# A change to a kernel

A Trainium2 kernel in raw Bass. Each change is traced through the code before it is run; then its result is given, and at the end why.

## The inputs

From the reference program:

~~~python
D_MODEL = 1024
BATCH = 1
SEQ = 1024
DEPTH = 2
CHUNK = 64
N_META = 16
N_A_LAYERS = DEPTH // 2
N_B_LAYERS = DEPTH - N_A_LAYERS
GDN_HEADS = 8
GDN_HEAD_DIM = 128
GDN_WIDTH = GDN_HEADS * GDN_HEAD_DIM
CONV_WIDTH = 4
SB_HEADS = 16
SB_HEAD_DIM = 64
SB_WIDTH = SB_HEADS * SB_HEAD_DIM
SB_BLOCK = 128
D_FF = -(-(8 * D_MODEL) // (3 * 256)) * 256
GDN_IN_COLS = 4 * GDN_WIDTH + 2 * GDN_HEADS
EPS = 1e-6
kernel_name = "yoco_gdn_stickbreaking_hybrid"
_drawn_inputs = setup_inputs
def setup_inputs(seed: int = 0) -> dict:
    key = jax.random.key(seed)
    ks = jax.random.split(key, 20)
    f32 = jnp.float32
    dense = lambda k, shape, fan_in: jax.random.normal(k, shape, f32) * (fan_in ** -0.5)
    gain = lambda k, shape: 1.0 + 0.02 * jax.random.normal(k, shape, f32)
    dt = jnp.exp(jax.random.uniform(ks[5], (N_A_LAYERS, GDN_HEADS), f32, math.log(1e-3), math.log(1e-1)))
    return {
        "x": jax.random.normal(ks[0], (BATCH, SEQ, D_MODEL), f32),
        "meta_tokens": jax.random.normal(ks[1], (N_META, D_MODEL), f32),
        "gdn_norm_g": gain(ks[2], (N_A_LAYERS, D_MODEL)),
        "gdn_w_in": dense(ks[3], (N_A_LAYERS, D_MODEL, GDN_IN_COLS), D_MODEL),
        "gdn_conv_w": dense(ks[4], (N_A_LAYERS, CONV_WIDTH, 3 * GDN_WIDTH), CONV_WIDTH),
        "gdn_a_log": jnp.log(jax.random.uniform(ks[6], (N_A_LAYERS, GDN_HEADS), f32, 1.0, 16.0)),
        "gdn_dt_bias": dt + jnp.log(-jnp.expm1(-dt)),
        "gdn_onorm_g": gain(ks[7], (N_A_LAYERS, GDN_HEAD_DIM)),
        "gdn_w_out": dense(ks[8], (N_A_LAYERS, GDN_WIDTH, D_MODEL), GDN_WIDTH),
        "kv_norm_g": gain(ks[9], (D_MODEL,)),
        "w_kv": dense(ks[10], (D_MODEL, 2 * SB_WIDTH), D_MODEL),
        "sb_norm_g": gain(ks[11], (N_B_LAYERS, D_MODEL)),
        "sb_w_q": dense(ks[12], (N_B_LAYERS, D_MODEL, SB_WIDTH), D_MODEL),
        "sb_w_o": dense(ks[13], (N_B_LAYERS, SB_WIDTH, D_MODEL), SB_WIDTH),
        "ffn_norm_g": gain(ks[14], (DEPTH, D_MODEL)),
        "ffn_w_gate_up": dense(ks[15], (DEPTH, D_MODEL, 2 * D_FF), D_MODEL),
        "ffn_w_down": dense(ks[16], (DEPTH, D_FF, D_MODEL), D_FF),
        "final_norm_g": gain(ks[17], (D_MODEL,)),
    }
def setup_inputs(seed=0):
    import zlib
    import numpy as np
    out = dict(_drawn_inputs(seed))
    spreads = {}
    factors = {'gdn_onorm_g': 4.438,
     'kv_norm_g': 5.395,
     'sb_norm_g': 8.0,
     'ffn_norm_g': 3.021,
     'final_norm_g': 2.872}
    for name, (base, spread) in spreads.items():
        noise = np.random.default_rng([zlib.crc32(name.encode()), seed]).standard_normal(out[name].shape)
        drawn = base * np.exp(spread * noise) if base else spread * noise
        out[name] = __import__('jax').numpy.asarray(drawn.astype(out[name].dtype))
    for name, factor in factors.items():
        out[name] = (out[name] * factor).astype(out[name].dtype)
    return out
~~~

## The kernel

This version passes the check below. Parts that the changes do not touch are left out, as marked.

~~~python
import concourse.bass as bass
from concourse import mybir
from contextlib import ExitStack
F32 = mybir.dt.float32
F32R = mybir.dt.float32r
BF16 = mybir.dt.bfloat16
ALU = mybir.AluOpType
ACT = mybir.ActivationFunctionType
D = 1024
KT = D // 128
SEQ = 1024
META = 16
L = SEQ + META
# ... lines 14 to 19 left out
GW = HG * C
LEVELS = 7
BELOW = [(2, 4, 26, 2), (4, 8, 13, 4), (8, 16, 6, 8), (16, 32, 3, 16), (32, 40, 2, 32)]
WIDTH = [52, 52, 48, 48, 64]
TXW = 2 * C + 256
NEG = -1e30
LOG_EXP = "natural_log_exp_and_others"
QB = SEQ // 128
PAIRS = 8
ALL_CH = [(0, 348), (348, 346), (694, 346)]
# ... lines 30 to 35 stand in the diff
        self.job0 = prev.job0 + prev.jobs if prev else 0
        self.mm0 = prev.mm0 + prev.mm if prev else 0
        self.mm = (jobs if mm_jobs is None else mm_jobs) * self.nch
        self.slot0 = [prev.slot0[s] + prev.used(s) for s in range(6)] if prev else [0] * 6
    def used(self, s):
        return len(range(s, self.jobs, self.ring)) if s < self.ring else 0
P_IN = Phase(32, 4, ALL_CH, None)
P_GO = Phase(8, 4, ALL_CH, P_IN)
P_F0 = Phase(6 * FG, 6, ALL_CH, P_GO, 4 * FG)
P_KV = Phase(16, 4, ALL_CH, P_F0)
P_Q = Phase(8, 4, SEQ_CH, P_KV)
P_O = Phase(8, 4, SEQ_CH, P_Q)
P_F1 = Phase(6 * FG, 6, SEQ_CH, P_O, 4 * FG)
# ... lines 49 to 51 left out
def level_blocks(b):
    full = C // (2 * b)
    rest = C - full * 2 * b
    return ([(0, full, 2 * b)] if full else []) + ([(full * 2 * b, 1, rest)] if rest else [])
# ... lines 56 to 71 left out
            n += 1
        if u in V_SLOT and j < PAIRS - 1:
            no["V", j + 1, V_SLOT[u]] = n
            n += 1
    return no
TURN_NO = turn_numbers()
def last_turn(U):
    return TURN_NO["P", U, len(TURNS[UNITS[U % NU][1]]) - 1]
def z_place(U):
    u = U % NU
# ... lines 82 to 88 stand in the diff
    ds = bass.ds
    s_in = nc.dram_tensor("s_in", (NC, 128, 32 * C), F32).ap()
    s_kh = nc.dram_tensor("s_kh", (8, 128, L), F32).ap()
    s_kl = nc.dram_tensor("s_kl", (8, 128, L), F32).ap()
    s_dv = nc.dram_tensor("s_dv", (8, 128, L), F32).ap()
    s_g = nc.dram_tensor("s_g", (NC, 8, C), F32).ap()
    s_qh = nc.dram_tensor("s_qh", (8, 128, SEQ), F32).ap()
    s_ql = nc.dram_tensor("s_ql", (8, 128, SEQ), F32).ap()
    s_in_w = s_in.rearrange("c p (t j) -> t p c j", t=32)
    w_in = gdn_w_in[0].rearrange("(k p) n -> p k n", p=128)
# ... lines 99 to 105 left out
    with ctx:
# ... lines 107 to 110 left out
        hT = keep("hT", [128, KT, L])
# ... lines 112 to 118 left out
        with ExitStack() as a:
# ... lines 120 to 140 left out
            WL45 = [over_x(f"WL{s}", [128, D], F32R) for s in (4, 5)]
            WH45 = [over_x(f"WH{s}", [128, D], F32R) for s in (4, 5)]
            gact = over_x("gact", [128, L])
            aact = over_x("aact", [128, L])
            AH = over_x("AH", [128, 2, L], F32R)
            AL = over_x("AL", [128, 2, L], F32R)
# ... lines 147 to 254 left out
        WL = [keep(f"WL{s}", [128, D], F32R) for s in range(4)] + WL45
        WH = [keep(f"WH{s}", [128, D], F32R) for s in range(4)] + WH45
        YH = keep("YH", [128, KT, L], F32R)
        YL = keep("YL", [128, KT, L], F32R)
        PS = ctx.enter_context(nc.psum_tensor("PS", [128, 8, 512], F32))
        raw_in = [sem(f"raw_in{s}") for s in range(6)]
        w_gain, w_hi, w_lo, mm_chunk, taken, d_mm, d_add = (sem(n) for n in (
            "w_gain", "w_hi", "w_lo", "mm_chunk", "taken", "d_mm", "d_add"))
        y_hi, y_lo, sq_r, acc_r, ss_r, ssln, r_r = (sem(n) for n in (
            "y_hi", "y_lo", "sq_r", "acc_r", "ss_r", "ssln", "r_r"))
# ... lines 265 to 274 left out
        gate_r, silu_g, gate_2, act_a, act_h, act_l = (sem(n) for n in (
            "gate_r", "silu_g", "gate_2", "act_a", "act_h", "act_l"))
        o_out = [sem(f"o_out{i}") for i in range(4)]
        block = ctx.enter_context(nc.Block())
        SQ0 = {P_GO: 0, P_F0: 24, P_O: 27}
        ACC0 = {P_GO: 0, P_F0: 21, P_O: 30}
        R0 = {P_GO: 0, P_F0: 3, P_O: 6}
        SQ_END, R_END = 43, 8
        Y0 = {"x": 0, P_GO: 9, P_F0: 19, P_O: 22}
# ... lines 284 to 291 left out
        def lower(t, v):
            first, step, count, width = BELOW[v]
            lead = max(0, first + width - step)
            return t[..., lead:lead + step * count].rearrange(("p (m w) -> p m w" if len(t.shape) == 2 else "p h (m w) -> p h m w"),
                                                              w=step)[..., first - lead:first - lead + width]
# ... lines 297 to 334 left out
        PLACE = {P_GO: {lc: i for i, lc in enumerate(GO_ORDER)},
# ... lines 336 to 341 left out
        def _(sp):
# ... lines 343 to 401 left out
            def plain(ph, first):
                for l in range(first, ph.jobs):
                    sp.wait_ge(mm_chunk, ph.mm0 + ph.nch * (l - 3))
                    weight(ph, l)
            def gate_up(ph, layer, s, col):
                sp.dma_start(slot3(raw[s]), w_gu[layer][:, :, ds(col, 128)]).then_inc(raw_in[s], 16)
            def down_rows(layer, s, row):
                sp.dma_start(raw[s][:, :], w_dn[layer][ds(row, 1)].rearrange("a p n -> p (a n)")).then_inc(raw_in[s], 16)
            def ffn(ph, layer, before):
                nch, DU = ph.nch, 8 * ph.nch
                d0 = 24 * FG * layer
                for s, col in ((0, 0), (1, FF), (2, 128), (3, FF + 128)):
                    sp.wait_ge(mm_chunk, before.mm0 + before.nch * (before.jobs - 3 + s))
                    gate_up(ph, layer, s, col)
                sp.wait_ge(mm_chunk, ph.mm0)
                gate_up(ph, layer, 4, 256)
                down_rows(layer, 5, 0)
                sp.wait_ge(mm_chunk, ph.mm0 + nch)
                down_rows(layer, 0, 1)
                def group(g, last):
                    for s, col in ((1, FF), (2, 128), (3, FF + 128), (4, 256)):
                        sp.wait_ge(mm_chunk, g * (4 * nch) + (ph.mm0 + nch * (s + 1) - 4 * nch))
                        if s == 4 and last:
                            down_rows(layer, 4, g * 2)
                        else:
                            gate_up(ph, layer, s, g * 256 + col)
                    sp.wait_ge(d_mm, g * DU + d0)
                    if last:
                        down_rows(layer, 5, g * 2 + 1)
                    else:
                        down_rows(layer, 5, g * 2)
                        down_rows(layer, 0, g * 2 + 1)
                with sp.Fori(1, FG - 1) as g:
                    group(g, False)
                group(FG - 1, True)
# ... lines 437 to 442 left out
            ffn(P_F0, 0, P_GO)
            sp.wait_ge(d_mm, 24 * (FG - 1))
# ... lines 445 to 452 left out
            def load_pair(j):
                KL, KH, QS = keys_of(j)
                for b in range(2):
                    head = slice(64 * b, 64 * b + 64)
                    for half in range(2):
                        rows = slice(64 * half, 64 * half + 64)
                        sp.dma_start(KL[b][rows, :].bitcast(F32), s_kl[j, head]).then_inc(t_load[b], 16)
                        sp.dma_start(QS[b][rows, :].bitcast(F32), (s_qh, s_ql)[half][j, head]).then_inc(t_load[b], 16)
# ... lines 461 to 487 left out
            for t in range(QB):
# ... lines 489 to 495 left out
        def _(pool):
# ... lines 497 to 537 left out
            for i in ON_POOL:
                t0, n, _ = TILES[i]
                pool.wait_ge(y_hi, i + 1)
                pool.tensor_tensor(YL[:, :, t0:t0 + n], hT[:, :, t0:t0 + n], YH[:, :, t0:t0 + n].bitcast(F32),
                                   ALU.subtract).then_inc(y_lp, 1)
            def squares(h, g):
                pool.wait_ge(c_load, 16 * (h + 1))
                if h:
                    pool.wait_ge(cs["ss"][g], h)
                src = Xqk[:, :, :].rearrange("p (w h) j -> p w h j", w=2)[:, :, HG * g:HG * g + HG, :]
                pool.tensor_tensor(sq[g][:, :, :].rearrange("p w (h j) -> p w h j", h=HG), src, src,
                                   ALU.mult).then_inc(cs["sq"][g], 1)
            for j, (h, s) in enumerate(IN_JOBS):
# ... lines 551 to 553 left out
                if j == 27:
                    squares(0, 0)
                    squares(0, 1)
# ... lines 557 to 603 left out
            for c in range(-1, NC + 1):
# ... lines 605 to 616 left out
                if head and h:
                    squares(h, 0)
# ... lines 619 to 625 left out
                if head and h:
                    squares(h, 1)
# ... lines 628 to 639 left out
            def accumulate(ph):
                for l in range(1, ph.jobs):
                    for ch, (t0, n) in enumerate(ph.chunks):
                        pool.wait_ge(sq_r, SQ0[ph] + ph.nch * l + ch + 1)
                        pool.tensor_tensor(sqa[:, t0:t0 + n], sqa[:, t0:t0 + n], sqt[:, 0:n], ALU.add).then_inc(acc_r, 1)
            def ffn(ph, layer):
                nch, chs = ph.nch, ph.chunks
                t00 = chs[0][0]
                a0 = 6 * FG * layer
                with pool.Fori(0, FG) as g:
                    for t in range(2):
                        for ch, (t0, n) in enumerate(chs):
                            o = slice(t0 - t00, t0 - t00 + n)
                            pool.wait_ge(silu_g, g * (2 * nch) + (a0 + nch * t + ch + 1))
# ... lines 654 to 663 stand in the diff
                if l // 8 != 1:
                    pool.dma_start((s_kh, None, s_qh)[l // 8][m], partH[b][:, 0:n].bitcast(F32)).then_inc(stored[b], 16)
                    pool.dma_start((s_kl, None, s_ql)[l // 8][m], partL[b][:, 0:n].bitcast(F32)).then_inc(stored[b], 16)
                else:
                    pool.dma_start(s_dv[m], partL[b][:, :].bitcast(F32)).then_inc(stored[b], 16)
            for l in range(23):
                store(l)
                if l == 19:
                    pool.memset(dV0[:, 0:8, 64:192], 0.0).then_inc(t_zero, 1)
                    pool.memset(dV0[:, 8, :], 0.0).then_inc(t_zero, 1)
# ... lines 674 to 684 left out
        def _(act):
            def hi(s, count):
                act.wait_ge(raw_in[s], count)
                act.activation(WH[s][:, :], raw[s][:, :], ACT.Copy).then_inc(w_hi, 1)
            def hi_scaled(s, count):
                act.wait_ge(w_gain, count)
                act.activation(WH[s][:, :], raw[s][:, :], ACT.Copy).then_inc(w_hi, 1)
# ... lines 692 to 704 left out
            for i, (t0, n, _) in enumerate(TILES):
                act.wait_ge(x_tr, 2 * i + (1 if i < 2 else 3))
                act.activation(hT[:, 0:4, t0:t0 + n], PS[:, 4 + 2 * (i % 2), :].rearrange("p (k n) -> p k n", k=4)[:, :, 0:n],
                               ACT.Copy).then_inc(x_cpa, 1)
                if i == 3:
                    hi_scaled(0, 1)
                act.wait_ge(x_cpa, i + 1)
                act.wait_ge(x_cpv, i + 1)
                act.activation(YH[:, :, t0:t0 + n], hT[:, :, t0:t0 + n], ACT.Copy).then_inc(y_hi, 1)
                if i == 5:
                    hi_scaled(1, 2)
            for i, (t0, n, t) in enumerate(TILES):
# ... lines 717 to 723 left out
            hi_scaled(2, 3)
# ... lines 725 to 730 left out
            hi_scaled(3, 4)
            def in_job(j):
# ... lines 733 to 740 left out
                if j + 4 < len(IN_JOBS):
                    hi_scaled(j % 4, j + 5)
# ... lines 743 to 803 left out
            def result(t, g):
                act.wait_ge(cs["op"][g], t + 1)
                if t:
                    act.wait_ge(cs["oss"][g], t)
                    act.wait_ge(cs["on"][g], 2 * t)
                act.activation(osq[g][:, :], PS[:, 4 + g + 2 * (t == NC - 1), 0:GW], ACT.Square).then_inc(cs["oc"][g], 1)
                act.activation(o[g][:, :], PS[:, 4 + g + 2 * (t == NC - 1), 0:GW], ACT.Copy).then_inc(cs["oc"][g], 1)
# ... lines 811 to 817 left out
            def high(ch, g):
                t0, n = ALL_CH[ch]
# ... lines 820 to 825 left out
            for c in range(-1, NC + 1):
# ... lines 827 to 848 left out
                if tail:
                    result(t, 1)
                if head:
                    masked(h, 1)
                if tail:
                    result(t, 0)
# ... lines 855 to 893 left out
            def residual(ph, nxt):
# ... lines 895 to 897 left out
                for l in range(ph.jobs):
                    for ch, (t0, n) in enumerate(ph.chunks):
# ... lines 900 to 903 left out
                        act.activation(dst, hT[:, l, t0:t0 + n], ACT.Square).then_inc(sq_r, 1)
# ... lines 905 to 907 left out
                for ch, (t0, n) in enumerate(ph.chunks):
                    rsqrt(rs[:, t0:t0 + n], PS[:, 2 * ph.nch + ch % 2, 0:n], R0[ph] + ch)
                hi(3, 16 * (nxt.slot0[3] + 1))
            def ffn(ph, layer):
                nch, chs = ph.nch, ph.chunks
                t00 = chs[0][0]
                W = chs[-1][0] + chs[-1][1] - t00
                DU = 8 * nch
                d0 = 24 * FG * layer
                a0 = 6 * FG * layer
                def silu(g, t):
                    for ch, (t0, n) in enumerate(chs):
                        o = slice(t0 - t00, t0 - t00 + n)
                        act.wait_ge(gate_r, g * (2 * nch) + (a0 + nch * t + ch + 1))
                        act.activation(gact[:, o], gact[:, o], ACT.Silu).then_inc(silu_g, 1)
                def high(g, t):
                    act.wait_ge(act_a, g * (2 * nch) + (a0 + nch * (t + 1)))
                    act.wait_ge(d_mm, g * DU + d0)
                    act.activation(AH[:, t, 0:W], aact[:, 0:W], ACT.Copy).then_inc(act_h, 1)
# ... lines 927 to 941 left out
                with act.Fori(0, FG - 1) as g:
                    body(g, True)
                body(FG - 1, False)
                return high
            residual(P_GO, P_F0)
            last_high = ffn(P_F0, 0)
            hi_scaled(0, 33)
            hi_scaled(1, 34)
            last_high(FG - 1, 1)
            act.preload_act_table_set(LOG_EXP)
            for ch, (t0, n) in enumerate(ALL_CH):
                act.wait_ge(d_add, 24 * (FG - 1) + 8 * (ch + 1))
                act.activation(YH[:, :, t0:t0 + n], hT[:, :, t0:t0 + n], ACT.Copy).then_inc(y_hi, 1)
                if ch == 2:
                    act.wait_ge(ss_r, R0[P_F0] + 1)
# ... lines 957 to 963 stand in the diff
                b, n = l % 2, L if l < 16 else SEQ
                if l // 8 == 1:
                    return
                done = TAKEN0[P_KV] + 3 * (l + 1) if l < 16 else TAKEN0[P_Q] + 2 * (l - 15)
                act.wait_ge(taken, done)
                if l > 1:
                    act.wait_ge(stored[b], stored_by(l - 2))
                act.activation(partH[b][:, 0:n], obuf[:, b, 0:n], ACT.Copy).then_inc(t_hi, 1)
            for l in range(23):
                high_part(l)
                if l < 20:
                    hi_scaled(l % 4, 32 + l + 5)
# ... lines 976 to 1033 left out
            def result(ch):
                act.wait_ge(t_ot, 4 * PAIRS - 2 * ch)
                act.activation(XH[:, PAIRS - 1, META + 512 * ch:META + 512 * ch + 512], oT[:, 512 * ch:512 * ch + 512],
                               ACT.Copy).then_inc(t_oh, 1)
            result(1)
            result(0)
            residual(P_O, P_F1)
            last_high = ffn(P_F1, 1)
            last_high(FG - 1, 1)
            act.preload_act_table_set(LOG_EXP)
            for t in range(QB):
# ... lines 1045 to 1054 left out
        def _(dve):
            def lo(s, count):
                dve.wait_ge(w_hi, count)
                dve.tensor_tensor(WL[s][:, :], raw[s][:, :], WH[s][:, :].bitcast(F32), ALU.subtract).then_inc(w_lo, 1)
# ... lines 1059 to 1062 left out
            def low(i):
                t0, n, _ = TILES[i]
                dve.wait_ge(y_hi, i + 1)
                dve.tensor_tensor(YL[:, :, t0:t0 + n], hT[:, :, t0:t0 + n], YH[:, :, t0:t0 + n].bitcast(F32),
                                  ALU.subtract).then_inc(y_lo, 1)
            for i, (t0, n, _) in enumerate(TILES):
                dve.wait_ge(x_tr, 2 * i + (2 if i < 2 else 4))
                dve.tensor_copy(hT[:, 4:8, t0:t0 + n],
# ... lines 1071 to 1088 left out
            dve.sem_inc(y_lo, len(ON_POOL))
            dve.tensor_tensor(pick[:, :], ident[:, 0:16], ident[:, 32:48], ALU.add).then_inc(p_cp, 1)
            dve.wait_ge(p_cp, 3)
            dve.tensor_tensor(pick[:, :], pick[:, :], ident[:, 64:80], ALU.add).then_inc(p_cp, 1)
# ... lines 1093 to 1096 left out
            dve.tensor_tensor(pick[:, :], pick[:, :], ident[:, 96:112], ALU.add).then_inc(p_cp, 1)
# ... lines 1098 to 1108 left out
            def decay_rows(ch):
                t0, n = ALL_CH[ch]
                dve.wait_ge(ab_mm, ch + 1)
                dve.tensor_tensor(abT[:, t0:t0 + n], PS[:, 6 + ch % 2, 0:n], rsA[:, t0:t0 + n], ALU.mult).then_inc(ab_cp, 1)
            def in_job(j):
# ... lines 1114 to 1121 left out
                for ch, (t0, n) in enumerate(ALL_CH):
# ... lines 1123 to 1125 left out
                if s < 3:
# ... lines 1127 to 1130 left out
                    for i in range(4):
# ... lines 1132 to 1134 left out
                        else:
                            dve.wait_ge(conv, 4 * j + i)
                            y = dve.scalar_tensor_tensor(cac[:, :], cin[:, i:i + L], w, cac[:, :], ALU.mult, ALU.add)
# ... lines 1138 to 1164 left out
            dve.tensor_tensor(t80[0][:, :, :], a3, dtb[:, :].unsqueeze(1).broadcast_to([C, NC, 8]), ALU.add).then_inc(sml, 1)
# ... lines 1166 to 1171 left out
            dve.tensor_tensor(t80[0][:, :, :], t80[0][:, :, :], t80[1][:, :, :], ALU.add).then_inc(sml, 1)
            dve.tensor_scalar(t80[2][:, :, :], t80[2][:, :, :], 1.0, None, ALU.add).then_inc(sml, 1)
# ... lines 1174 to 1187 left out
            def differences(h, g):
# ... lines 1189 to 1192 left out
                for i in range(HG):
                    dve.scalar_tensor_tensor(dec[g][:, i * C:(i + 1) * C], gBc[0:C, HG * g + i, :],
                                             sm[:, h, HG * g + i:HG * g + i + 1], negm[:, :], ALU.subtract, ALU.add)
                dve.tensor_tensor(kdx[g][:, :].unsqueeze(2), gBc[0:C, HG * g:HG * g + HG, C - 1:C],
                                  sm[:, h, HG * g:HG * g + HG].unsqueeze(2), ALU.subtract).then_inc(cs["dm"][g], 1)
# ... lines 1198 to 1220 left out
            def first_m(h, g):
                dve.wait_ge(cs["ft"][g], h + 1)
                ps3 = by_head(PS[0:C, 2 * g + 1, 0:GW])
                dve.tensor_tensor(split(by_head(MB[g][:, :])[:, :, 0:52], 0), lower(ps3, 0),
                                  lower(ident[0:C, 0:C], 0).unsqueeze(1).broadcast_to([C, HG, 26, 2]), ALU.add).then_inc(cs["mh"][g], 1)
                dve.tensor_tensor(by_head(M[g][:, :]), ps3,
                                  ident[0:C, 0:C].unsqueeze(1).broadcast_to([C, HG, C]), ALU.add).then_inc(cs["u"][g], 1)
            def add_u(c, v, g):
                dve.wait_ge(cs["xu"][g], 6 * c + v + 1)
                if v < 5:
                    dst = upper(by_head(M[g][:, :]), v)
                    y = split(by_head(PS[0:C, 2 * g + 1, 0:4 * WIDTH[v]]), v)
                    if v < 3:
# ... lines 1234 to 1236 left out
                        dve.tensor_tensor(new, y[:, :, 1:2 * n:2, :], old, ALU.add).then_inc(cs["mh"][g], 1)
                        dve.wait_ge(cs["mh"][g], 4 * c + v + 2)
                    dve.tensor_tensor(dst, y, dst, ALU.add).then_inc(cs["u"][g], 1)
                else:
                    dst = by_head(U[c % 2][g][0:64, :])[:, :, 64:C]
                    dve.tensor_tensor(dst, by_head(PS[0:64, 2 * g, 0:160]), dst, ALU.add).then_inc(cs["uf"][g], 1)
            def residue(t, g):
# ... lines 1244 to 1247 left out
                dve.tensor_tensor(Ru[g][:, :], V[t % 2][g][:, :], PS[0:C, 4 + g + 2 * (t == NC - 1), :], ALU.subtract).then_inc(cs["r"][g], 1)
# ... lines 1249 to 1253 left out
            def state(t, g):
                dve.wait_ge(cs["sp"][g], t + 1)
                dve.wait_ge(cs["sm2"][g], t + 1)
                dve.tensor_tensor(S[g][:, :], PS[:, 6 + g, :], S[g][:, :], ALU.add).then_inc(cs["snew"][g], 1)
# ... lines 1258 to 1265 left out
            def low(ch, g):
                t0, n = ALL_CH[ch]
                dve.wait_ge(x_hi, 2 * ch + g + 1)
                dve.tensor_tensor(XL[:, HG * g:HG * g + HG, t0:t0 + n], onx[:, HG * g:HG * g + HG, t0:t0 + n],
                                  XH[:, HG * g:HG * g + HG, t0:t0 + n].bitcast(F32), ALU.subtract).then_inc(x_lo, 1)
            for c in range(-1, NC + 1):
# ... lines 1272 to 1276 left out
                if c == NC:
                    lo(2, P_GO.job0 + 3)
                    lo(3, P_GO.job0 + 4)
# ... lines 1280 to 1329 left out
                if c == NC - 1:
                    lo(0, P_GO.job0 + 1)
                    lo(1, P_GO.job0 + 2)
# ... lines 1333 to 1339 left out
            def residual(ph, col, yc):
                if ph is P_O:
                    for s in (2, 3):
                        lo(s, ph.job0 + s + 1)
                t00, t01 = ph.chunks[0][0], ph.chunks[-1][0] + ph.chunks[-1][1]
                def add(l, ch):
                    t0, n = ph.chunks[ch]
                    dve.wait_ge(mm_chunk, ph.mm0 + PLACE[ph][l, ch] + 1)
                    dst = hT[:, l, t0:t0 + n]
                    dve.tensor_tensor(dst, PS[:, ph.nch * (l % 2) + ch, 0:n], dst, ALU.add).then_inc(taken, 1)
                if ph is P_GO:
                    for l, ch in GO_ORDER[0:6]:
                        add(l, ch)
                for l in range(ph.jobs):
                    g = pvec[:, col + l:col + l + 1]
                    for ch, (t0, n) in enumerate(ph.chunks):
                        dst = hT[:, l, t0:t0 + n]
                        if l > 1 or ph is P_O:
                            add(l, ch)
                        if l == ph.jobs - 1:
                            dve.wait_ge(taken, TAKEN0[ph] + ph.nch * l + ch + 1)
                            dve.tensor_scalar(YH[:, l, t0:t0 + n], dst, g, None, ALU.mult).then_inc(y_hi, 1)
                            dve.wait_ge(y_hi, yc + l + ch + 1)
                            dve.scalar_tensor_tensor(YL[:, l, t0:t0 + n], dst, g, YH[:, l, t0:t0 + n].bitcast(F32),
                                                     ALU.mult, ALU.subtract).then_inc(y_lo, 1)
                    if l < ph.jobs - 1:
                        dve.wait_ge(taken, TAKEN0[ph] + max(PLACE[ph][l, ch] for ch in range(ph.nch)) + 1)
                        dve.tensor_scalar(YH[:, l, t00:t01], hT[:, l, t00:t01], g, None, ALU.mult).then_inc(y_hi, 1)
                        dve.wait_ge(y_hi, yc + l + 1)
                        dve.scalar_tensor_tensor(YL[:, l, t00:t01], hT[:, l, t00:t01], g, YH[:, l, t00:t01].bitcast(F32),
                                                 ALU.mult, ALU.subtract).then_inc(y_lo, 1)
                    if l:
                        lo((l - 1) % 4, ph.job0 + l + 4)
                lo(3, ph.job0 + ph.jobs + 4)
            def ffn(ph, layer):
                nch, chs = ph.nch, ph.chunks
                t00 = chs[0][0]
                W = chs[-1][0] + chs[-1][1] - t00
                DU = 8 * nch
                d0 = 24 * FG * layer
                a0 = 6 * FG * layer
                banks = down_banks(nch)
                def gate(g, t):
                    dve.wait_ge(act_a, g * (2 * nch) + (a0 + nch * t))
                    for ch, (t0, n) in enumerate(chs):
                        o = slice(t0 - t00, t0 - t00 + n)
                        dve.wait_ge(mm_chunk, g * (4 * nch) + (ph.mm0 + 2 * nch * t + ch + 1))
                        dve.tensor_tensor(gact[:, o], PS[:, ch, 0:n], rs[:, t0:t0 + n], ALU.mult).then_inc(gate_r, 1)
                def up(g, t):
                    dve.wait_ge(act_h, g * 2 + (t + 2 * FG * layer))
                    dve.wait_ge(act_l, g * 2 + (t + 2 * FG * layer))
                    for ch, (t0, n) in enumerate(chs):
                        o = slice(t0 - t00, t0 - t00 + n)
                        dve.wait_ge(gate_2, g * (2 * nch) + (a0 + nch * t + ch + 1))
                        dve.wait_ge(mm_chunk, g * (4 * nch) + (ph.mm0 + nch * (2 * t + 1) + ch + 1))
                        dve.tensor_tensor(aact[:, o], PS[:, nch + ch, 0:n], gact[:, o], ALU.mult).then_inc(act_a, 1)
                    dve.wait_ge(act_h, g * 2 + (t + 1 + 2 * FG * layer))
                    dve.wait_ge(act_a, g * (2 * nch) + (a0 + nch * (t + 1)))
                    dve.tensor_tensor(AL[:, t, 0:W], aact[:, 0:W], AH[:, t, 0:W].bitcast(F32), ALU.subtract).then_inc(act_l, 1)
                def add(g, u, banks=banks):
                    ch, m = u // 8, u % 8
                    t0, n = chs[ch]
                    dve.wait_ge(d_mm, g * DU + (d0 + u + 1))
                    if u == 0:
                        dve.wait_ge(d_add, g * DU + d0)
                    dst = hT[:, m, t0:t0 + n]
                    dve.tensor_tensor(dst, PS[:, banks[u % len(banks)], 0:n], dst, ALU.add).then_inc(d_add, 1)
                def body(g):
                    j = ph.job0 + 1
# ... lines 1409 to 1417 left out
                    for u in range(DU):
                        add(g, u)
                    lo(4, g * 6 + (j + 10))
                for ch in range(nch):
                    dve.wait_ge(r_r, R0[P_O if layer else P_GO] + ch + 1)
                gate(0, 0)
                lo(4, ph.job0 + 5)
                with dve.Fori(0, FG - 1) as g:
                    body(g)
                g = FG - 1
                up(g, 0)
                lo(5, ph.job0 + 6 * g + 6)
                if not layer:
                    gain(0, KVN, 16 * (P_KV.slot0[0] + 1))
                gate(g, 1)
                if not layer:
                    lo(0, P_KV.job0 + 1)
                    gain(1, KVN, 16 * (P_KV.slot0[1] + 1))
                up(g, 1)
                if not layer:
# ... lines 1438 to 1455 stand in the diff
                for i, w in enumerate((4, 2, 1)):
                    dve.wait_ge(acc_r, a + i)
                    dve.tensor_tensor(sqb[:, b, 0:w, 0:n], sqb[:, b, 0:w, 0:n], sqb[:, b, w:2 * w, 0:n], ALU.add).then_inc(acc_r, 1)
            def scan(U):
                n = z_place(U)[1]
                dve.wait_ge(t_kp, U + 1)
                P = P_of(U)[:, 0:n][:, ::-1]
                dve.tensor_tensor_scan(P, P, P, 1.0, ALU.mult, ALU.bypass).then_inc(t_p, 1)
            def low_part(l):
                m, b, n = l % 8, l % 2, L if l < 16 else SEQ
                x = obuf[:, b, 0:n]
                if l > 1:
                    dve.wait_ge(stored[b], stored_by(l - 2))
                if l // 8 == 1:
                    dve.wait_ge(taken, TAKEN0[P_KV] + 3 * (l + 1))
                    d = partL[b][:, :].bitcast(F32)
                    dve.tensor_tensor(d[:, 1:L], x[:, 0:L - 1], x[:, 1:L], ALU.subtract)
                    dve.tensor_scalar(d[:, 0:1], x[:, 0:1], -1.0, None, ALU.mult)
                    dve.tensor_copy(bias[:, m, 0, :], x[:, 0:SEQ].rearrange("p (i q) -> p i q", q=128)[:, :, 127])
                    dve.tensor_copy(bias[:, m, 1, :], x[:, META:L].rearrange("p (i q) -> p i q", q=128)[:, :, 127]).then_inc(t_lo, 1)
                else:
# ... lines 1477 to 1485 stand in the diff
                    if l == P_KV.jobs + P_Q.jobs - 1:
                        scan(0)
                        scan(1)
                    if l > 1:
                        dve.wait_ge(t_lo, l - 1)
                    else:
                        dve.wait_ge(stored[b], 16 * 16)
                    for ch, (t0, n) in enumerate(ph.chunks):
                        o0 = t0 - ph.chunks[0][0]
                        if l == 0:
                            dve.wait_ge(r_r, R0[P_F0] + ch + 1)
                        dve.wait_ge(mm_chunk, ph.mm0 + ph.nch * m + ch + 1)
                        bank = ph.nch * b + ch if ph is P_KV else q_bank(m, ch)
                        dve.tensor_tensor(obuf[:, b, o0:o0 + n], PS[:, bank, 0:n], rs[:, t0:t0 + n],
# ... lines 1500 to 1502 left out
                    if l + 3 < P_KV.jobs + P_Q.jobs:
                        lo((l + 3) % 4, P_KV.job0 + l + 4)
# ... lines 1505 to 1507 left out
            residual(P_GO, FN, Y0[P_GO])
            ffn(P_F0, 0)
            project()
            def outputs(j, ch):
# ... lines 1512 to 1516 left out
                for w, (q0, q1) in enumerate(((0, 96), (96, 128))):
                    v = bias[:, j, w, 4 * ch:4 * ch + 4].unsqueeze(2).broadcast_to([128, 4, q1 - q0])
                    dve.tensor_tensor(dst[:, :, q0:q1], src[:, :, q0:q1], v, ALU.add).then_inc(t_ot, 1)
            def pair_result(j):
                dve.wait_ge(t_oh, j + 1)
                dve.tensor_tensor(XL[:, j, META:L], oT[:, :], XH[:, j, META:L].bitcast(F32), ALU.subtract).then_inc(t_ol, 1)
            for unit in range(2, PAIRS * NU):
# ... lines 1524 to 1528 left out
                    pair_result(j - 1)
                if j and u in (1, 2):
                    outputs(j - 1, 2 - u)
                if j == PAIRS - 1 and u in (8, 10):
                    lo(u // 2 - 4, P_O.job0 + u // 2 - 3)
            for ch in (1, 0):
                outputs(PAIRS - 1, ch)
                dve.wait_ge(t_oh, PAIRS + 1 - ch)
                cols = slice(META + 512 * ch, META + 512 * ch + 512)
                dve.tensor_tensor(XL[:, PAIRS - 1, cols], oT[:, 512 * ch:512 * ch + 512], XH[:, PAIRS - 1, cols].bitcast(F32),
# ... lines 1539 to 1545 stand in the diff
            def chunk(s, bank, t0, n, hi=YH, low=YL, late=None):
                for k in range(KT):
                    if late and k == KT - 1:
                        pe.wait_ge(*late)
                    wh, wl = WH[s][:, 128 * k:128 * k + 128], WL[s][:, 128 * k:128 * k + 128]
                    xh, xl = hi[:, k, t0:t0 + n], low[:, k, t0:t0 + n]
                    pe.matmul(PS[:, bank, 0:n], wl, xh, start=(k == 0), stop=False)
                    pe.matmul(PS[:, bank, 0:n], wh, xl, start=False, stop=False)
                    m = pe.matmul(PS[:, bank, 0:n], wh, xh, start=False, stop=(k == KT - 1))
                m.then_inc(mm_chunk, 1)
            def turn_in(i):
# ... lines 1557 to 1562 left out
                for half in range(2):
                    for k in range(4):
                        f = 4 * half + k
                        m = pe.transpose(PS[:, 4 + 2 * (i % 2) + half, 128 * k:128 * k + n], xin[0:n, t, 128 * f:128 * f + 128],
                                         ident[0:n, 0:n])
                    m.then_inc(x_tr, 1)
            def first_chunk(j, ch):
                t0, n = ALL_CH[ch]
                pe.wait_ge(w_lo, j + 1)
                pe.wait_ge(y_lo, Y_NEED[ch][0])
# ... lines 1573 to 1586 left out
            def decay_products(ch):
                t0, n = ALL_CH[ch]
# ... lines 1589 to 1592 left out
                for k in range(2):
                    for q in range(4):
                        f = 2 * q + k
                        m = pe.matmul(PS[32 * q:32 * q + 32, 6 + ch % 2, 0:n], wab[:, f, :], hT[:, f, t0:t0 + n], start=(k == 0),
# ... lines 1597 to 1619 left out
            def in_job(j):
                pe.wait_ge(w_lo, j + 1)
                for ch, (t0, n) in enumerate(ALL_CH):
# ... lines 1623 to 1786 left out
            def go_chunk(l, ch):
                t0, n = ALL_CH[ch]
                pe.wait_ge(w_lo, P_GO.job0 + l + 1)
# ... lines 1790 to 1877 left out
            def residual(ph, nxt):
# ... lines 1879 to 1884 left out
                else:
                    for l in range(ph.jobs):
                        pe.wait_ge(w_lo, ph.job0 + l + 1)
                        for ch, (t0, n) in enumerate(ph.chunks):
# ... lines 1889 to 1893 left out
                pe.wait_ge(w_lo, nxt.job0 + 1)
                for ch, (t0, n) in enumerate(nxt.chunks):
                    pe.wait_ge(y_lo, Y0[ph] + 8 + ch)
# ... lines 1897 to 1901 left out
            def total(ph, ch):
                t0, n = ph.chunks[ch]
                pe.wait_ge(acc_r, ACC0[ph] + ph.nch * (ph.jobs - 2) + ch + 1)
                if ch >= 2:
                    pe.wait_ge(ssln, R0[ph] + ch - 1)
                pe.matmul(PS[:, 2 * ph.nch + ch % 2, 0:n], ones[:, :], sqa[:, t0:t0 + n], start=True, stop=True).then_inc(ss_r, 1)
            def ffn(ph, layer):
                nch, chs = ph.nch, ph.chunks
                DU = 8 * nch
                d0 = 24 * FG * layer
# ... lines 1912 to 1942 stand in the diff
                            pe.wait_ge(act_a, g * (2 * nch) + (s0 + nch))
# ... lines 1944 to 1956 stand in the diff
            def scores(U):
                j, u = divmod(U, NU)
                h, i = UNITS[u]
                KL, KH, QS = keys_of(j)
                z0, n = z_place(U)
                q = QS[h][:, 128 * i:128 * i + 128]
                if u in (0, 2):
                    pe.wait_ge(t_load[u // 2], 96 * (j + 1))
                if U > 1:
                    pe.wait_ge(t_kp, U - 1 if u else U)
# ... lines 1967 to 2005 left out
            def weigh(U):
# ... lines 2007 to 2009 left out
                bank, c0 = 6 + i // 4, 128 * (i % 4)
# ... lines 2011 to 2013 left out
                for k in range(i + 1):
                    for h in range(2):
                        pe.matmul(PS[64 * h:64 * h + 64, bank, c0:c0 + 128], V[:, k, 192 * h:192 * h + 64],
                                  P[h][:, 128 * k:128 * k + 128], start=(k == 0), stop=False, tile_position=(0, 64 * h))
                for h in range(2):
                    m = pe.matmul(PS[64 * h:64 * h + 64, bank, c0 + 96:c0 + 128], V[:, i + 1, 192 * h:192 * h + 64],
# ... lines 2020 to 2027 left out
                if parts > 1:
                    turn(U, 1)
                if U and (U - 1) % 4 > 1:
                    weigh(U - 1)
                if parts > 2:
                    turn(U, 2)
                if u in V_SLOT and j < PAIRS - 1:
                    turn_values(j + 1, V_SLOT[u])
            def project():
# ... lines 2037 to 2048 stand in the diff
                    if ph is P_Q and m == 1:
                        pe.wait_ge(taken, TAKEN0[P_Q])
                    if ph is P_Q and m == P_Q.jobs - 1:
                        scores(0)
                        turn_values(0, 0)
                        turn_values(0, 1)
                        scores(1)
                        turn_values(0, 2)
                        pe.wait_ge(t_ca, 3)
                    for ch, (t0, n) in enumerate(ph.chunks):
                        if l == 0:
                            pe.wait_ge(y_lo, Y0[P_F0] + ch + 1)
# ... lines 2061 to 2068 stand in the diff
                    pe.wait_ge(d_add, 24 * FG + 16 * (FG - 1) + 8)
                else:
                    pe.wait_ge(d_add, 24 * FG + 16 * FG)
                if t:
                    v = max(i for i in range(t) if OUT_BANK[i] == b) if b in OUT_BANK[:t] else None
                    if v is not None:
                        pe.wait_ge(x_cpv, 9 + v + 1)
                for k in range(KT):
                    m = pe.transpose(PS[:, b + k // 4, 128 * (k % 4):128 * (k % 4) + 128],
                                     hT[:, k, META + 128 * t:META + 128 * t + 128], ident[:, :])
                m.then_inc(x_tr, 1)
            residual(P_GO, P_F0)
            ffn(P_F0, 0)
# ... lines 2082 to 2089 left out
            for t in range(4, QB):
                final(t)
# ... lines 2092 to 2109 left out
~~~

## The check

Each version is built for the chip and then run in the instruction-level simulator with its race detector on. The run must end, and the outputs must be finite and agree with the reference within bounds. A version can fail by a data race, a semaphore race, a deadlock, NaN or inf, wrong values, a read of memory that it has not written, or a refusal by the build. The simulator fills memory that was never written with NaN and refuses most reads of bytes that still belong to an earlier tile. The race detector takes semaphore waits and drains, with what follows from them, as order. Queue order serves between TensorE's matmuls and transposes, except in the row-tile case below; on another engine it does not order a compute instruction's write after an earlier compute instruction's read, whatever the distance. It also counts as data races, when nothing orders them, two engines on one PSUM bank and 32-partition quadrant, reads included; two matmuls from different row tiles of one tiling mode into one bank and quadrant; and two Pool instructions in which different Q7 cores both read or both write the same 16 partitions, the cores being counted from each operand's start partition. A wait on an engine's compute instruction covers its earlier compute instructions. Most reads of SBUF or PSUM bytes last written under another tensor's name are refused, padding included.

## Change 1, to the kernel above

~~~diff
--- before.py
+++ after.py
@@ -30,6 +30,7 @@
 SEQ_CH = [(META, 512), (META + 512, 512)]
 SEQ_NCH = [(META + 256 * i, 256) for i in range(4)]
 FG = FF // 256
+FIN0 = 9
 class Phase:
     def __init__(self, jobs, ring, chunks, prev, mm_jobs=None):
         self.jobs, self.ring, self.chunks, self.nch = jobs, ring, chunks, len(chunks)
@@ -82,7 +83,7 @@
     n = META + 128 * (UNITS[u][1] + 1)
     return (0 if u % 2 == 0 else 2048 - max(n, 512)), n
 def down_banks(nch):
-    return list(range(2 * nch, 8)) + list(range(nch, 2 * nch))
+    return [6, 7, 4, 5, 3] if nch == 3 else [4, 5, 6, 7, 2, 3]
 def trunk(nc, x, meta_tokens, gdn_norm_g, gdn_w_in, gdn_conv_w, gdn_a_log, gdn_dt_bias, gdn_onorm_g,
           gdn_w_out, kv_norm_g, w_kv, sb_norm_g, sb_w_q, sb_w_o, ffn_norm_g, ffn_w_gate_up,
           ffn_w_down, final_norm_g, out):
@@ -654,10 +655,6 @@
                             pool.tensor_tensor(gact[:, o], gact[:, o], rs[:, t0:t0 + n], ALU.mult).then_inc(gate_2, 1)
             accumulate(P_GO)
             ffn(P_F0, 0)
-            for ch, (t0, n) in enumerate(ALL_CH):
-                pool.wait_ge(y_hi, Y0[P_F0] + ch + 1)
-                pool.tensor_tensor(YL[:, :, t0:t0 + n], hT[:, :, t0:t0 + n], YH[:, :, t0:t0 + n].bitcast(F32),
-                                   ALU.subtract).then_inc(y_lo, 1)
             def store(l):
                 m, b, n = l % 8, l % 2, L if l < 16 else SEQ
                 pool.wait_ge(t_lo, l + 1)
@@ -957,7 +954,7 @@
                 act.activation(sqb[:, ch % 2, :, 0:n], hT[:, :, t0:t0 + n], ACT.Square).then_inc(sq_r, 1)
                 if ch == 1:
                     hi_scaled(2, 35)
-                    hi_scaled(3, 36)
+            hi_scaled(3, 36)
             for ch, (t0, n) in enumerate(ALL_CH):
                 rsqrt(rs[:, t0:t0 + n], PS[:, 6 + ch % 2, 0:n], R0[P_F0] + ch)
             def high_part(l):
@@ -1438,18 +1435,23 @@
                     lo(1, P_KV.job0 + 2)
                 for u in range(DU):
                     add(g, u, banks[:4] if layer else banks)
-                    if layer and u >= 11 and u % 2:
-                        result((u - 11) // 2)
-                    if not layer and u == 7:
+                    if layer and 0 <= u - FIN0 - 1 < 4:
+                        result(u - FIN0 - 1)
+                    if not layer and u == 1:
                         gain(2, KVN, 16 * (P_KV.slot0[2] + 1))
-                    if not layer and u == 15:
-                        squares(0)
+                    if not layer and u in (13, 21):
+                        rest(u // 8 - 1)
             def result(t):
                 z = PS[:, :, :].rearrange("p b n -> p (b n)")[:, 512 * OUT_BANK[t]:512 * OUT_BANK[t] + D]
                 if t == 0:
                     dve.wait_ge(c_dt, 48)
                 dve.wait_ge(r_r, R_END + t + 1)
                 dve.scalar_tensor_tensor(fo[:, t % 4, :], z, fsq[:, t:t + 1], gB[:, :], ALU.mult, ALU.mult).then_inc(x_cpv, 1)
+            def rest(ch):
+                t0, n = ALL_CH[ch]
+                dve.wait_ge(y_hi, Y0[P_F0] + ch + 1)
+                dve.tensor_tensor(YL[:, :, t0:t0 + n], hT[:, :, t0:t0 + n], YH[:, :, t0:t0 + n].bitcast(F32),
+                                  ALU.subtract).then_inc(y_lo, 1)
             def squares(ch):
                 n, b, a = ALL_CH[ch][1], ch % 2, ACC0[P_F0] + 3 * ch
                 dve.wait_ge(sq_r, SQ0[P_F0] + ch + 1)
@@ -1477,9 +1479,11 @@
                     dve.wait_ge(t_hi, l + 1 if l < 8 else l - 7)
                     dve.tensor_tensor(partL[b][:, 0:n], x, partH[b][:, 0:n].bitcast(F32), ALU.subtract).then_inc(t_lo, 1)
             def project():
+                squares(0)
+                rest(2)
                 lo(2, P_KV.job0 + 3)
+                squares(1)
                 gain(3, KVN, 16 * (P_KV.slot0[3] + 1))
-                squares(1)
                 squares(2)
                 for l in range(P_KV.jobs + P_Q.jobs):
                     ph, m, b = (P_KV, l, l % 2) if l < P_KV.jobs else (P_Q, l - P_KV.jobs, l % 2)
@@ -1539,7 +1543,7 @@
                                   ALU.subtract).then_inc(t_ol, 1)
             residual(P_O, FN + 8, Y0[P_O])
             ffn(P_F1, 1)
-            for t in range(3, QB):
+            for t in range(4, QB):
                 result(t)
         @block.tensor
         def _(pe):
@@ -1912,31 +1916,38 @@
                 s0 = 6 * FG * layer
                 banks = down_banks(nch)
                 t00 = chs[0][0]
-                def down(g, sa, sb, banks, finish=None):
+                def half(g, u, t, sl, bank):
+                    ch, m = u // 8, u % 8
+                    t0, n = chs[ch]
+                    wh, wl = WH[sl][:, 128 * m:128 * m + 128], WL[sl][:, 128 * m:128 * m + 128]
+                    ah, al = AH[:, t, t0 - t00:t0 - t00 + n], AL[:, t, t0 - t00:t0 - t00 + n]
+                    pe.matmul(PS[:, bank, 0:n], wl, ah, start=(t == 0), stop=False)
+                    pe.matmul(PS[:, bank, 0:n], wh, al, start=False, stop=False)
+                    return pe.matmul(PS[:, bank, 0:n], wh, ah, start=False, stop=(t == 1))
+                def down(g, sa, sb, banks, first, finish=None):
+                    for u in range(first):
+                        half(g, u, 0, sa, banks[u])
                     pe.wait_ge(act_l, g * 2 + (2 + 2 * FG * layer))
                     for u in range(DU):
-                        ch, m = u // 8, u % 8
-                        t0, n = chs[ch]
-                        bank = PS[:, banks[u % len(banks)], 0:n]
+                        bank = banks[u % len(banks)]
                         if u >= len(banks):
                             pe.wait_ge(d_add, g * DU + (d0 + u - len(banks) + 1))
-                        for t, s in ((0, sa), (1, sb)):
-                            wh, wl = WH[s][:, 128 * m:128 * m + 128], WL[s][:, 128 * m:128 * m + 128]
-                            ah, al = AH[:, t, t0 - t00:t0 - t00 + n], AL[:, t, t0 - t00:t0 - t00 + n]
-                            pe.matmul(bank, wl, ah, start=(t == 0), stop=False)
-                            pe.matmul(bank, wh, al, start=False, stop=False)
-                            y = pe.matmul(bank, wh, ah, start=False, stop=(t == 1))
-                        y.then_inc(d_mm, 1)
-                        if finish and u >= 9 and u % 2:
-                            finish((u - 9) // 2)
+                        if u >= first:
+                            half(g, u, 0, sa, bank)
+                        if u == 0 and first:
+                            pe.wait_ge(w_lo, 6 * g + ph.job0 + 6)
+                        half(g, u, 1, sb, bank).then_inc(d_mm, 1)
+                        if finish and FIN0 <= u:
+                            finish(u)
+                def between(u):
+                    if u - FIN0 < 4:
+                        final(u - FIN0)
                 def body(g, last):
                     j = ph.job0 + 1
                     for k, (s, bank0) in enumerate(((1, nch), (2, 0), (3, nch), (4, 0))):
                         if k == 3 and last:
                             break
                         pe.wait_ge(w_lo, g * 6 + (j + k + 1))
-                        if k == 0:
-                            pe.wait_ge(d_add, g * DU + d0)
                         if k == 1:
                             pe.wait_ge(gate_r, g * (2 * nch) + (s0 + nch))
                         if k == 2:
@@ -1944,13 +1955,19 @@
                         if k == 3:
                             pe.wait_ge(gate_r, g * (2 * nch) + (s0 + 2 * nch))
                         for ch, (t0, n) in enumerate(chs):
+                            if k == 0 and ch == 1:
+                                pe.wait_ge(d_add, g * DU + d0)
                             chunk(s, bank0 + ch, t0, n)
                     if last:
-                        pe.wait_ge(w_lo, g * 6 + (j + 5))
-                        down(g, 4, 5, banks[:4] if layer else banks, final if layer else None)
+                        pe.wait_ge(w_lo, g * 6 + (j + 4))
+                        pe.wait_ge(act_l, g * 2 + (1 + 2 * FG * layer))
+                        if layer == 0:
+                            pe.wait_ge(act_a, 2 * nch * g + nch)
+                        down(g, 4, 5, banks[:4] if layer else banks, 4, between if layer else None)
                     else:
                         pe.wait_ge(w_lo, g * 6 + (j + 6))
-                        down(g, 5, 0, banks)
+                        down(g, 5, 0, banks, 0)
+                        pe.wait_ge(d_add, g * DU + (d0 + DU - 4))
                 with pe.Fori(0, FG - 1) as g:
                     body(g, False)
                 body(FG - 1, True)
@@ -2037,12 +2054,9 @@
                 def total_kv(ch):
                     n = ALL_CH[ch][1]
                     pe.wait_ge(acc_r, ACC0[P_F0] + 3 * ch + 3)
-                    if ch == 0:
-                        pe.wait_ge(d_add, 24 * FG)
                     if ch == 2:
                         pe.wait_ge(ssln, R0[P_F0] + 1)
                     pe.matmul(PS[:, 6 + ch % 2, 0:n], ones[:, :], sqb[:, ch % 2, 0, 0:n], start=True, stop=True).then_inc(ss_r, 1)
-                total_kv(0)
                 for l in range(P_KV.jobs + P_Q.jobs):
                     ph, m = (P_KV, l) if l < P_KV.jobs else (P_Q, l - P_KV.jobs)
                     pe.wait_ge(w_lo, P_KV.job0 + l + 1)
@@ -2061,8 +2075,11 @@
                         if m >= 2:
                             pe.wait_ge(taken, TAKEN0[ph] + ph.nch * (m - 2) + ch + 1)
                         chunk(l % 4, ph.nch * (m % 2) + ch if ph is P_KV else q_bank(m, ch), t0, n)
-                        if l == 0 and ch < 2:
-                            total_kv(ch + 1)
+                        if l == 0 and ch == 2:
+                            pe.wait_ge(d_add, 24 * FG)
+                            total_kv(0)
+                        if l == 1 and ch > 0:
+                            total_kv(ch)
             def final(t):
                 b = OUT_BANK[t]
                 if t < 4:
~~~

### Trace

1. The diff, in order.
   - `FIN0 = 9` is new.
   - `down_banks`: for nch 3 the list was [6,7,3,4,5] and is now [6,7,4,5,3]. For nch 2 it stays [4,5,6,7,2,3].
   - Pool loses the three YL subtractions, with their `y_hi` waits and `y_lo` increments.
   - ACT: `hi_scaled(3, 36)` moves after the ch loop.
   - DVE tail of `ffn`: `gain(2)` moves to u==1, `rest(0)`/`rest(1)` come at u 13 and 21, `squares(0)` moves out, and layer 1 calls `result` at u 10..13.
   - DVE `project`: `squares(0)`, `rest(2)`, `lo(2)`, `squares(1)`, `gain(3)`, `squares(2)`. The final loop starts at 4.
   - PE `ffn`: units are split into halves, `first` = 4 in the last group, the `d_add` wait of k==0 moves to ch==1, and a wait is added at the body's end.
   - PE `project`: `total_kv` moves to l==0, ch==2 and to l==1.

2. Constants. D_FF = 11*256 = 2816, so FG = 11. Layer 0 has nch 3, DU 24, d0 = a0 = s0 = 0. Layer 1 has nch 2, DU 16.

3. The moved `d_add` wait. Does k==0, ch 0 overwrite an unread down bank? In layer 0 it writes bank 3. The body ended with `d_add >= g*24 + 20`, which covers units 0..19. Units 20..23 sit at list indices 0..3, banks 6,7,4,5; bank 3 belonged to unit 19. In layer 1 it writes bank 2; the end wait covers units 0..11, unit 10 was the last on bank 2, and units 12..15 sit on 4..7. Bank 4 (or 3) is written at ch==1 after `d_add >= g*DU + d0`. Both layers are ordered. For g=0 the value is d0, the count before this layer's first group, the same wait as before for ch 1.

4. Ordinary down with `first` = 0: each unit takes t=0 with start=True and then t=1 in one bank, and reuse waits `d_add >= g*DU + d0 + u - len + 1`. Unit 5 in layer 0 goes to bank 6 after unit 0 is added. The first units use 6,7 and then 4,5,3; the up(t=1) reads of 3..5 are covered by `act_l >= 2g + 2`, since DVE increments it after those reads. That closes.

5. Last group, layer 0, g=10. The PE runs k=0 (banks 3..5, up t=0), k=1 (banks 0..2), k=2 (banks 3,4,5, up t=1), then leaves at k==3. It then waits:
   - `w_lo >= 6g + job0 + 5`;
   - `act_l >= 21`;
   - `act_a >= 2*nch*g + nch` = 63.

   It next issues `half(g, u, 0, sa, banks[u])` for u 0..3: banks 6, 7, 4, 5. Who still needs banks 4 and 5? DVE `up(g, 1)` reads `PS[:, nch + ch, 0:n]`, which is banks 3, 4, 5 as just filled by k=2.

6. Does any of the three waits cover those reads? Counting `act_a`: groups 0..9 give 60, `up(10, 0)` gives 61..63, and `up(10, 1)` gives 64..66. So 63 is reached before a single read of `up(10, 1)`. It is also the value k==2 needs for reusing these banks, so it adds no order here. `act_l >= 21` is the increment of `up(10, 0)`; `up(10, 1)` brings 22. `w_lo >= 6g + job0 + 5` is the `lo(4, g*6 + (j + 10))` at the end of the loop body for g=9: 54 + job0 + 11 = 65 + job0, that is, 6*10 + job0 + 5. That comes before `up(10, 0)` on DVE. The waits that do cover the reads, `act_l >= 22` in `down`, stand after the four halves.

7. Could the DVE reads be first anyway? `up(10, 1)`, ch 1 waits for the `mm_chunk` of k=2, ch 1, and for `gate_2` of t=1. Before it DVE runs `lo(5)`, `gate(g, 1)`, `lo(0)` and `gain(1)`. The PE needs nothing more after k=2 and goes on with units 0 and 1 in banks 6, 7, then unit 2 with start=True into bank 4 (columns 0:348). Neither side has an edge from DVE's read to this write. The matmul writes columns that DVE has yet to read or is reading, in the same bank and quadrants. This is a conflict by address and by bank; the Trainium skill says that PE writing while VectorE reads one bank and quadrant is a collision, and that hardware does not arbitrate. Unit 3 does the same in bank 5. The values multiplied into `aact` may also be the down partial sums.

8. Layer 1: `banks[:4]` is 4,5,6,7 and `up` reads 2 and 3, so its early halves meet no unread up result. AH and AL of t=0 are ready by `act_l >= 2g + 1 + 22`. The second half of unit 0 waits `w_lo >= 6g + job0 + 6`, which `lo(5)` gives before `up(g, 1)`: no cycle.

9. Final tiles in layer 1: `final(0..3)` after units 9..12, `result(0..3)` after adds 10..13. `final(t < 4)` needs eight adds of this group, while unit 9's own reuse wait asks for 6, so DVE can supply 8 from units already issued. If a bank pair is reused two tiles later, `final(2)` after unit 11 needs `result(0)` after add 10, already issued. OUT_BANK is left out.

10. YL on DVE. `rest(0)` waits `y_hi` 20, which ACT gives after `d_add` 248; DVE reached 248 at u=7. `rest(1)` at u=21 follows add 15. Before `y_hi` ch 2, ACT passes `hi_scaled(2, 35)`, whose gain now comes at u==1. `rest(2)` then completes. PE's gate and up readings of YL ended before the `mm_chunk` values DVE waited for in `up(g, 1)`. The three `y_lo` increments keep their number.

11. Is there a cycle in `project`? PE l==0 needs `y_lo` from `rest(2)`, then `total_kv(0)` needs `squares(0)`, placed before it. ACT's third square waits `ss_r >= 4`, given by `total_kv(0)`; its `y_hi` stands before that as far as printed. `gain(3)` follows `squares(1)`, and `hi_scaled(3, 36)` follows it. `total_kv(1)` and `(2)` at l==1 need no `taken` wait, and `ssln` comes from ACT's first rsqrt. No cycle appears.

12. Ranking: the one fault is the unordered overwrite of banks 4 and 5 in the last layer-0 group. No count prevents it on any schedule, and the race detector works from waits. Nothing found before it stops the run. Wrong values would be a consequence only. The forecast is a data race between the PE early halves and DVE's `up(10, 1)`.

Verdict before the run: it fails with a data race (chance of passing: 4 in 100).

### Result

The version failed with a data race.

~~~text
PsumBankConflict: PSUM bank conflict (core 0): PE WRITE(PS) and the earlier DVE READ(PS) both use PSUM bank 4, partitions 0-31, and nothing orders them: the earlier instruction is DVE instruction #1397 and engine PE is only synchronized with DVE instructions through #1388.
Prior Instruction I-7007 : DVE TensorTensor wait:S[mm_chunk]>=251 out=[dt.float32@aact_set+348:[[1040, 128], [1, 346]]] in=[dt.float32@PS_set+2048:[[4096, 128], [1, 346]], dt.float32@gact_set+348:[[1040, 128], [1, 346]]] op=AluOpType.mult  update:S[act_a]++1
Current Instruction I-15126 :  PE Matmult out=[dt.float32@PS_set+2048:[[4096, 128], [1, 348]]] in=[dt.float32r@AH_set:[[2080, 128], [1, 348]], dt.float32r@WL4_set+256:[[1024, 128], [1, 128]]] start_tensor_calc=True stop_tensor_calc=False tile_size=(128, 128) tile_position=(0, 0) 
~~~

## Trying a fix

Steps 5 to 7 found it: the earlier read (`mm_chunk` 251, `act_a`) is `up(10, 1)` at ch 1 in bank 4; the current matmul, `WL4_set+256`, is early unit 2. `act_a` 63 precedes all three reads; 66 covers banks 4 and 5 and keeps four halves early.

~~~diff
--- before.py
+++ after.py
@@ -1963,5 +1963,5 @@
                         pe.wait_ge(act_l, g * 2 + (1 + 2 * FG * layer))
                         if layer == 0:
-                            pe.wait_ge(act_a, 2 * nch * g + nch)
+                            pe.wait_ge(act_a, 2 * nch * g + 2 * nch)
                         down(g, 4, 5, banks[:4] if layer else banks, 4, between if layer else None)
                     else:
~~~

At g = 10 the wait becomes 66, the last `act_a` of layer 0, so all reads of banks 3 to 5 come before the early halves. `up(10, 1)` needs only matmuls already issued, so no cycle arises. The halves still precede the `act_l` 22 wait. Layer 1 keeps banks 4 to 7 apart from its reads of 2 and 3. The main risk is a later fault in the moved `project` or `final` steps, which partly rest on left-out lines. Chance of passing: 88 in 100.

The patched version passed the check.

The run confirms that the early halves no longer meet `up(10, 1)`; it was not run on a chip. The patch cures the fault with a real edge and keeps four halves ahead of the `act_l` 22 wait. It gives up their overlap with those reads, also for units 0 and 1, whose banks 6 and 7 needed no such wait; passing 2 as `first` in layer 0, with the wait left at 63, should also remove the fault and keep these two free of that wait, while units 2 and 3 would come after the `act_l` 22 wait. That form was not run.

## Why change 1 failed

The rule is the message's: two engines on one PSUM bank and quadrant need an order between them. Before the change the `act_l` >= 22 wait stood ahead of every down matmul of this group, so it covered the reads.

On a chip the result could be wrong too, if the accesses meet in time or the write comes first: the Trainium skill's PSUM page says such an overlap raises `PSUM_COLLISION` without arbitration and spoils reads, and a start=True matmul overwrites unread results.

The trace in hindsight. The forecast of the failure was right, by the right cause. Steps 5 to 7 decided it. Steps 5 and 6 hold, and so does the conclusion of step 7. Its remark that the PE needs nothing more after k=2 is too strong: the PE still waits for `act_l` >= 21, which step 5 lists. `up(10, 0)` gives that value, so it orders no read of `up(10, 1)`. The counts stand: `act_a` 60, 63, 66; `w_lo` 65 + job0; reuse bound 6 at unit 9; `y_hi` 20; `d_add` 248. The failing run stopped at unit 2, so unit 3 in bank 5 was not reached. Step 9 left OUT_BANK open. The patched version keeps the moved `total_kv`, `rest` and `FIN0` lines and passes, so those doubts of steps 9 to 11 close for the checker.

To carry over. When accumulation halves are issued ahead of a wait, list what each early bank last held and check that some order still ahead of the halves covers its last use by another engine, whether a wait counts that use or something ordered after it. A wait that counts only the previous round's reader of the same bank does not.
